# A change to a kernel

A Trainium2 kernel in raw Bass. Each change is traced through the code before it is run; then its result is given, and at the end why.

## The inputs

From the reference program:

~~~python
D_MODEL = 2048
BATCH = 1
SEQ = 512
DEPTH = 1
PLE_DIM = 256
MLA_HEADS = 8
QK_NOPE = 128
QK_ROPE = 64
V_HEAD = 128
Q_LORA = 512
KV_LORA = 256
ROPE_THETA = 10000.0
Q_BLOCK = 128
SGU_GROUPS = 8
SGU_GROUP_DIM = 128
CHUNK = 128
MLA_WIDTH = MLA_HEADS * V_HEAD
SGU_WIDTH = SGU_GROUPS * SGU_GROUP_DIM
MIX_WIDTH = MLA_WIDTH + SGU_WIDTH
OFF_CKV = Q_LORA
OFF_KR = Q_LORA + KV_LORA
OFF_U = OFF_KR + QK_ROPE
OFF_V = OFF_U + SGU_WIDTH
IN_COLS = OFF_V + SGU_WIDTH
PEER_HEADS = 8
PEER_KEYS = 128
PEER_QDIM = 256
PEER_TOPK = 16
N_EXPERTS = PEER_KEYS * PEER_KEYS
EPS = 1e-6
kernel_name = "hymba_mla_sgu_peer_ple_block"
_drawn_inputs = setup_inputs
def setup_inputs(seed: int = 0) -> dict:
    key = jax.random.key(seed)
    ks = iter(jax.random.split(key, 40))
    def nrm(shape, scale):
        return jax.random.normal(next(ks), shape, dtype=jnp.float32) * scale
    def gain(shape):
        return 1.0 + nrm(shape, 0.02)
    L = DEPTH
    x = nrm((BATCH, SEQ, D_MODEL), 1.0)
    p = nrm((DEPTH, BATCH, SEQ, PLE_DIM), 1.0)
    positions = (jax.random.randint(next(ks), (BATCH, 1), 0, 4096, dtype=jnp.int32)
                 + jnp.arange(SEQ, dtype=jnp.int32)[None, :])
    return {
        "x": x,
        "p": p,
        "positions": positions,
        "g_mix": gain((L, D_MODEL)),
        "w_in": nrm((L, D_MODEL, IN_COLS), D_MODEL ** -0.5),
        "g_cq": gain((L, Q_LORA)),
        "w_uq": nrm((L, Q_LORA, MLA_HEADS * (QK_NOPE + QK_ROPE)), Q_LORA ** -0.5),
        "g_ckv": gain((L, KV_LORA)),
        "w_ukv": nrm((L, KV_LORA, MLA_HEADS * (QK_NOPE + V_HEAD)), KV_LORA ** -0.5),
        "g_ln_sgu": gain((L, SGU_GROUPS, SGU_GROUP_DIM)),
        "b_ln_sgu": nrm((L, SGU_GROUPS, SGU_GROUP_DIM), 0.02),
        "w_sgu": nrm((L, SGU_GROUPS, CHUNK, CHUNK), CHUNK ** -0.5),
        "b_sgu": gain((L, SGU_GROUPS, CHUNK)),
        "g_out_attn": gain((L, MLA_WIDTH)),
        "g_out_sgu": gain((L, SGU_WIDTH)),
        "w_out": nrm((L, MIX_WIDTH, D_MODEL), MIX_WIDTH ** -0.5),
        "g_ffn": gain((L, D_MODEL)),
        "w_peer_q": nrm((L, D_MODEL, PEER_HEADS * PEER_QDIM), D_MODEL ** -0.5),
        "peer_k1": nrm((L, PEER_HEADS, PEER_KEYS, PEER_QDIM // 2), (PEER_QDIM // 2) ** -0.5),
        "peer_k2": nrm((L, PEER_HEADS, PEER_KEYS, PEER_QDIM // 2), (PEER_QDIM // 2) ** -0.5),
        "peer_u": nrm((L, N_EXPERTS, D_MODEL), D_MODEL ** -0.5),
        "peer_v": nrm((L, N_EXPERTS, D_MODEL), PEER_HEADS ** -0.5),
        "g_ple": gain((L, D_MODEL)),
        "w_ple_gate": nrm((L, D_MODEL, D_MODEL), D_MODEL ** -0.5),
        "w_ple_proj": nrm((L, PLE_DIM, D_MODEL), PLE_DIM ** -0.5),
        "g_final": gain((D_MODEL,)),
    }
def setup_inputs(seed=0):
    import zlib
    import numpy as np
    out = dict(_drawn_inputs(seed))
    spreads = {}
    factors = {'g_cq': 3.633,
     'g_ckv': 2.765,
     'g_ln_sgu': 23.554,
     'b_ln_sgu': 25.01,
     'b_sgu': 16.718,
     'g_out_attn': 10.805,
     'g_out_sgu': 11.006,
     'g_ffn': 10.756,
     'g_ple': 64.0,
     'g_final': 7.494}
    for name, (base, spread) in spreads.items():
        noise = np.random.default_rng([zlib.crc32(name.encode()), seed]).standard_normal(out[name].shape)
        drawn = base * np.exp(spread * noise) if base else spread * noise
        out[name] = __import__('jax').numpy.asarray(drawn.astype(out[name].dtype))
    for name, factor in factors.items():
        out[name] = (out[name] * factor).astype(out[name].dtype)
    return out
~~~

## The kernel

This version passes the check below. Parts that the changes do not touch are left out, as marked.

~~~python
import math
import concourse.bass as bass
from concourse import mybir
from contextlib import ExitStack, contextmanager
P = 128
T = 512
NT = T // P
D = 2048
KD = D // P
HEADS = 8
ROPE_D = 64
QL, KVL = 512, 256
KQ, KKV = QL // P, KVL // P
SGU_TILES = 8
# ... lines 15 to 27 stand in the diff
BACK = [0, 1, 2, 3]
WIDE = 2048 // GROUP
HEAD_U = 3
ROUTE_U = HEAD_U * HEADS
ADDS_FIRST = 132
FIRST_PICK, LAST_PICK = ROUTE_U + 4, KEYS - GROUP - 2
U_PICKS, LATE = 70, 4
FIRST_SLOT = 2
def u_step(c):
    if c > KEYS - GROUP:
        return 2 * (U_PICKS - LATE) + min(c - KEYS + GROUP, 2 * LATE)
    return (min(max(c, FIRST_PICK), LAST_PICK) - FIRST_PICK) * 2 * (U_PICKS - LATE) // (LAST_PICK - FIRST_PICK)
def v_step(g, q):
    slots = GROUP * (NGROUPS - 1) - FIRST_SLOT
    return 2 * U_PICKS + max(0, GROUP * g + q - FIRST_SLOT) * 2 * (PICKS - U_PICKS) // slots
ROW_AT, ROW_USED, ROW_TURN = [], [], []
for _j in range(PICKS):
    _at = _j % 3 if _j < U_PICKS - LATE else 2 if _j < U_PICKS else 3 + _j % 2
    ROW_USED.append(max([j for j in range(_j) if ROW_AT[j] == _at], default=-1))
    ROW_TURN.append(1 + ROW_AT.count(_at))
    ROW_AT.append(_at)
# ... lines 49 to 92 left out
class Steps:
    def __init__(self, eng, sem):
        self.eng, self.sem, self.base, self.k = eng, sem, 0, 0
    def did(self, ins):
        ins.then_inc(self.sem, 1)
        self.k += 1
    def settle(self):
        self.eng.wait_ge(self.sem, self.base + self.k)
# ... lines 101 to 108 left out
def trunk_layer(nc, a, stream, out, gates_dram, pre_dram):
    F, R, U32, I32 = mybir.dt.float32, mybir.dt.float32r, mybir.dt.uint32, mybir.dt.int32
    ACT = mybir.ActivationFunctionType
    ALU = mybir.AluOpType
    AX = mybir.AxisListType.X
    base = (nc.sbuf_base + 31) // 32 * 32
    KB = 1024
    def at(name, shape, dt, offset):
        return nc.alloc_sbuf_tensor_at(name, [P] + shape, dt, offset=base + offset)
    H0, A0, RING0, W0, M0, C0 = 0, 32 * KB, 96 * KB, 144 * KB, 176 * KB, 192 * KB
    hT = at("hT", [KD, T], F, H0)
# ... lines 120 to 149 left out
    rows = [at(f"rows{i}", [2, D], F, o) for i, o in enumerate((W0, W0 + 16 * KB, W0 + 32 * KB, A0, A0 + 16 * KB))]
    gain_row = at("gain_row", [D], F, W0 + 24 * KB)
    b_rep = at("b_rep", [KD, P], F, W0 + 16 * KB)
    b_early = at("b_early", [KD, T], F, A0)
    b_acc = at("b_acc", [KD, P], F, A0 + 48 * KB)
# ... lines 155 to 184 left out
    tmp = [at(f"tmp{i}", [T], F, C0 + 2 * KB * i) for i in range(2)]
    sq = [at(f"sq{i}", [T], F, C0 + (4 + 2 * i) * KB) for i in range(2)]
    gates_r = at("gates_r", [NT, P], F, C0)
    idx_d = at("idx_d", [NTD, P], U32, C0 + 2 * KB)
    idx_s = at("idx_s", [P], U32, C0 + 2 * KB + 1536)
    pre_in = [at(f"pre_in{i}", [TD], F, C0 + 2 * KB * i) for i in range(2)]
    gate_in = [at(f"gate_in{i}", [TD], F, C0 + 4 * KB + 1536 * i) for i in range(2)]
    ut = [at(f"ut{i}", [TD], F, C0 + 7 * KB + 1536 * i) for i in range(2)]
    ssum = at("ssum", [T], F, C0 + 8 * KB)
    rstd = at("rstd", [T], F, C0 + 10 * KB)
# ... lines 195 to 204 stand in the diff
    pick_w = at("pick_w", [P], F, C0 + 13 * KB + 512)
    ones = at("ones", [P], F, C0 + 14 * KB)
    gains = at("gains", [NGAINS], F, C0 + 14 * KB + 512)
    smax = at("smax", [32], F, C0 + 14 * KB + 864)
    nbias = at("nbias", [32], F, C0 + 14 * KB + 992)
    rsum = at("rsum", [32], F, C0 + 14 * KB + 1120)
    rinv = at("rinv", [32], F, C0 + 14 * KB + 1248)
    idx_e = at("idx_e", [P], U32, C0 + 14 * KB + 864)
    held = at("held", [1], F, C0 + 14 * KB + 1376)
    rtok = at("rtok", [NT], F, C0 + 14 * KB + 1408)
    tok_base = at("tok_base", [NT], F, C0 + 14 * KB + 1440)
    zeros = at("zeros", [256], F, H0 + 31 * KB)
    ctx = ExitStack()
    with ctx:
        ps = ctx.enter_context(nc.psum_tensor("ps", [P, 8, 512], F))
        def sem(name):
            return ctx.enter_context(nc.semaphore(name))
# ... lines 222 to 257 left out
        gates_added = [sem(f"gates_added{i}") for i in range(2)]
        gates_loaded = [sem(f"gates_loaded{i}") for i in range(2)]
        gelu_done, act_gated, act_whi, act_wlo, h_acc, h_seeded = (
            sem("gelu_done"), sem("act_gated"), sem("act_whi"), sem("act_wlo"), sem("h_acc"), sem("h_seeded"))
# ... lines 262 to 270 stand in the diff
        sig_done, h_gated = sem("sig_done"), sem("h_gated")
        row_summed, row_mean, row_root, row_diag, row_spread = (
            sem("row_summed"), sem("row_mean"), sem("row_root"), sem("row_diag"), sem("row_spread"))
        out_ready, out_stored = sem("out_ready"), sem("out_stored")
        block = ctx.enter_context(nc.Block())
        a_tok = ps[:, 0:4, :].rearrange("p b (c d) -> p (b c) d", c=4)
        def rstd_of(name):
            return {"cq": rstdL, "ckv": rstdL, "sgu": rstdB}.get(name, rstd)
# ... lines 279 to 294 left out
        def _(sp):
            def load(n, src, parity):
# ... lines 297 to 301 left out
                sp.dma_start(raw[parity][:, :], src).then_inc(raw_loaded[parity], 16)
            sp.dma_start(raw[0][:, 0:1024], stream["v"][0, :, 0:1024]).then_inc(first_loaded, 16)
            sp.dma_start(gains[:, :], a["gains"]).then_inc(gains_loaded, 16)
            for i in range(8):
                sp.dma_start(hT[:, 2 * i:2 * i + 2, :], a["x"][:, 2 * i:2 * i + 2, :]).then_inc(x_loaded[i], 16)
# ... lines 307 to 338 left out
            for c in range(KEYS - GROUP, KEYS):
                load(nu + c, stream["pu"][c, :, :], c % 2)
                if c == KEYS - GROUP:
                    for b in range(2):
                        sp.wait_ge(gates_added[b], 16 * NTD * TOPK * HEADS // 2)
                    sp.wait_ge(b_loaded, 32 * SETS)
# ... lines 345 to 379 left out
            for half in range(2):
                t = slice(256 * half, 256 * half + 256)
                for i in range(4):
                    sp.wait_ge(out_ready, 16 * half + 4 * i + 4)
                    sp.dma_start(out[:, 4 * i:4 * i + 4, t], hT[:, 4 * i:4 * i + 4, t]).then_inc(out_stored, 16)
            sp.wait_ge(out_stored, 16 * 8)
# ... lines 386 to 391 stand in the diff
                                    base=0, pattern=[[-1, P]], channel_multiplier=1).then_inc(causal_built, 1)
            for dst, src in ((ident[:, :], a["consts"][:, 0:128]), (iota[:, :], a["consts"][:, 128:128 + TOPK])):
                pool.dma_start(dst, src).then_inc(consts_loaded, 16)
            pool.dma_start(tok_base[:, :], a["consts"][:, 386:390]).then_inc(consts_loaded, 16)
            pool.wait_ge(act_lo, 8)
            pool.dma_start(wsT[:, :, :], a["ws"]).then_inc(rows_loaded, 16)
            pool.dma_start(sgu_rows[:, :, :, :].rearrange("p a b c -> p (a b c)"),
                           a["rows"].partition_broadcast(P)).then_inc(rows_loaded, 16)
# ... lines 400 to 409 left out
            fills = -(-KEYS * TD // 2048)
            for i in range(fills):
                if i >= 2:
                    pool.wait_ge(gates_zeroed[i % 2], 16 * (i // 2))
                w = min(2048, KEYS * TD - 2048 * i)
                pool.dma_start(blank[:, 2048 * i:2048 * i + w].rearrange("p (a b) -> p a b", b=256),
                               zeros[:, :].unsqueeze(1).to_broadcast([P, w // 256, 256])).then_inc(gates_zeroed[i % 2], 16)
# ... lines 417 to 424 left out
            for i in (3, 0, 1, 2):
                if i == 0:
                    pool.wait_ge(score_done, HEADS * NT)
                pool.dma_start(hT[:, 4 * i:4 * i + 4, :], a["x"][:, 4 * i:4 * i + 4, :]).then_inc(x_again, 16)
# ... lines 429 to 433 left out
            def add_gates(n):
                h, r = divmod(n, NTD * TOPK)
                t, k = divmod(r, TOPK)
                if r == 0:
                    pool.wait_ge(routed, h + 1)
                    if h >= 1:
                        pool.wait_ge(gates_added[(h - 1) % 2], 16 * NTD * TOPK * ((h + 1) // 2))
                c = h * TOPK + k
                m = min(P, TD - t * P)
                pool.indirect_dma_start(
                    out=gates_flat, out_offset=bass.IndirectOffsetOnAxis(ap=idx_d[0:m, t, c:c + 1], axis=0),
                    in_=gates_r[0:m, t, c:c + 1], in_offset=None, compute_op=ALU.add).then_inc(gates_added[h % 2], 16)
            added = ADDS_FIRST
# ... lines 447 to 463 stand in the diff
                nc.gpsimd.tensor_tensor(pre_in[b][:, :], pre_in[b][:, :], gate_in[b][:, :], ALU.mult).then_inc(act_gated, 1)
            for j in range(U_PICKS - LATE + 1):
                gather(j)
                if j >= 1:
                    for n in range(added, min(added + 4, HEADS * NTD * TOPK)):
                        add_gates(n)
                        added = n + 1
            assert added == HEADS * NTD * TOPK
            for c in range(GROUP):
                apply_gates(c, c % 2)
# ... lines 474 to 486 stand in the diff
            def hi(n, parity, used, late=0):
                if isinstance(n, int):
                    at_n = raw_at(n)
# ... lines 490 to 496 left out
            def square(name, k, src):
# ... lines 498 to 500 left out
                A(sq[k0(k) % 2][:, :], src, ACT.Square).then_inc(sq_ready, 1)
            def root(name):
                act.wait_ge(mean_ready, NORMS[name] + 1)
                dst = rstd_of(name)
                A(dst[:, :], dst[:, :], ACT.Sqrt).then_inc(root_ready, 1)
# ... lines 506 to 508 left out
            def gain_hi(name, k):
                A(aH[:, k, :], hT[:, k, :], ACT.Copy, scale=gain(name, k)).then_inc(act_hi, 1)
# ... lines 511 to 533 left out
            A(causalR[:, :], rstd[:, 0:P], ACT.Copy).then_inc(consts_ready, 1)
# ... lines 535 to 597 left out
            for s in range(2):
                n = S0["ukv"] + s
                hi(n + 1, (n + 1) % 2, CUM[n - 1])
                for m in range(8):
                    act.wait_ge(tile_done, CUM[n - 1] + m + 1)
                    dst = kT[:, m, :] if s == 0 else vA[:, m % 4, 512 * (m // 4):512 * (m // 4) + 512]
                    A(dst, ps[:, 4 + m % 4, :], ACT.Copy).then_inc(kv_copied, 1)
# ... lines 605 to 649 left out
            def mixed_square(i, j):
                act.wait_ge(h_mixed, 2 * i + j + 1)
                act.wait_ge(sq_added, N_SQ["ffn"] - 1 + 2 * i + j)
                A(sq[j][:, :], hT[:, 2 * i + j, :], ACT.Square).then_inc(sq_ready, 1)
# ... lines 654 to 707 left out
            for r in range(4):
                act.wait_ge(b_tok_done, r + 1)
                A(b_early[:, 4 * r:4 * r + 4, TA:T], ps[:, r, :].rearrange("p (a b) -> p a b", a=4), ACT.Copy).then_inc(b_tok_early, 1)
# ... lines 711 to 715 left out
            def weight_hi(c, j, b, src):
                act.wait_ge(act_gated, c + 1)
                A(actH[b][:, j, 0:TD], src[:, :], ACT.Copy).then_inc(act_whi, 1)
            u_beat(ROUTE_U, 0, nu + ROUTE_U, 0)
            gate_exps(HEADS - 1)
            for r in range(4):
                act.wait_ge(tok_done_h, r + 1)
                A(hT[:, 4 * r:4 * r + 4, TA:T], ps[:, r, :].rearrange("p (a b) -> p a b", a=4), ACT.Copy).then_inc(tok_copied, 1)
            u_beat(ROUTE_U + 1, 1, nu + ROUTE_U + 1, 0)
            def weigh_pick(j):
                act.wait_ge(dot_done, j + 1)
                if j < A_PICKS:
                    d, w, g = dots[:, j:j + 1], pick_w[:, j:j + 1], gates_r[:, NTD, j:j + 1]
                else:
                    i = j - A_PICKS
                    d, w, g = dots_b[:, i:i + 1], pick_wb[:, i:i + 1], gates_b[:, i:i + 1]
                A(d, d, ACT.Gelu_apprx_tanh).then_inc(dot_gelu, 1)
                act.wait_ge(dot_gelu, j + 1)
                if j == A_PICKS:
                    act.wait_ge(b_loaded, 32 * SETS)
                A(w, d, ACT.Copy, scale=g).then_inc(pick_weighed, 1)
# ... lines 737 to 745 stand in the diff
                    act.wait_ge(routed, HEADS)
                if 0 <= c - ROUTE_U - 6 < SETS:
                    bring_set(c - ROUTE_U - 6)
# ... lines 749 to 758 left out
            def seed(v):
                k = v % KD
                act.wait_ge(h_acc, v - 3)
                A(ps[:, 4 + k % 4, 0:TD], hT[:, k, 0:TD], ACT.Copy).then_inc(h_seeded, 1)
            def unload(v):
# ... lines 764 to 766 left out
                A(hT[:, k, 0:TD], ps[:, 4 + k % 4, 0:TD], ACT.Copy).then_inc(h_acc, 1)
# ... lines 768 to 772 left out
            def v_beat(g, q, b, m, i, tail=False):
                hi(nv + GROUP * g + q + 1, (q + 1) % 2, CUM[m + q - 1] + 4 * GROUP * i)
                turn(KD * g + 2 * q - 1)
                if isinstance(g, int) and (g, q) == (0, 0):
                    gelu(KEYS - 1, 1)
                    store_chunk(KEYS - 1, 1)
                    act.wait_ge(b_tok_early, 4)
                    A(b_tok[:, :, :], b_early[:, :, TA:T], ACT.Copy).then_inc(b_tok_ready, 1)
# ... lines 781 to 793 left out
            for q in range(GROUP):
                v_beat(g, q, 1, nv + GROUP * g, 0, tail=True)
                if q == 1:
                    for r in range(4):
                        act.wait_ge(back_done, r + 1)
                        A(hT[:, 4 * r:4 * r + 4, TA:T], ps[:, BACK[r], :].rearrange("p (a b) -> p a b", a=4),
                          ACT.Copy).then_inc(back_copied, 1)
                    act.wait_ge(back_copied, 4)
                if q == 5:
# ... lines 803 to 809 stand in the diff
                    gain_hi("ple", k)
            act.wait_ge(h_acc, 16 * g + KD)
            square("ple", KD - 1, hT[:, KD - 1, :])
            gain_hi("ple", KD - 1)
# ... lines 814 to 821 left out
            def gate_tile(i, j):
# ... lines 823 to 829 left out
                A(sq[j][:, :], hT[:, 2 * i + j, :], ACT.Square).then_inc(sq_ready, 1)
# ... lines 831 to 837 left out
            for half in range(2):
                t = slice(256 * half, 256 * half + 256)
                for j in range(2):
# ... lines 841 to 845 left out
                    A(sq[j][:, t], hT[:, 14 + j, t], ACT.Square).then_inc(sq_ready, 1)
                row_root_of(2 + half, slice(2 * half, 2 * half + 2))
        @block.vector
        def _(dve):
# ... lines 850 to 853 left out
            def lo(n, parity):
                dve.wait_ge(hi_ready, n + 1)
                src = raw[raw_at(n) if isinstance(n, int) else parity]
                V.tensor_tensor(wL[parity][:, :], src[:, :], wH[parity][:, :].bitcast(F), ALU.subtract).then_inc(lo_ready, 1)
            def add_square(name, k, first=False, par=None):
# ... lines 859 to 865 left out
                else:
                    dve.wait_ge(sq_added, n)
                    V.tensor_tensor(ssum[:, :], ssum[:, :], s[:, :], ALU.add).then_inc(sq_added, 1)
            def mean_of(name, width, bank):
                dst = rstd_of(name)
                dve.wait_ge(sum_done, NORMS[name] + 1)
                V.tensor_scalar(dst[:, :], ps[:, bank, :], 1.0 / width, EPS, ALU.mult, ALU.add).then_inc(mean_ready, 1)
            def row_mean_of(n, width, bank, t):
                dve.wait_ge(row_summed, n)
                V.tensor_scalar(rtok[:, t], ps[:, bank, t], 1.0 / width, EPS, ALU.mult, ALU.add).then_inc(row_mean, 1)
            def row_inverse(n, t, diag=diag):
# ... lines 877 to 880 left out
                V.tensor_tensor(diag[:, t, :], ident[:, :].unsqueeze(1).to_broadcast([P, count, P]),
                                rtok[:, t].unsqueeze(2).to_broadcast([P, count, P]), ALU.mult).then_inc(row_diag, 1)
            def inverse_root(name, width, bank):
                mean_of(name, width, bank)
                dst = rstd_of(name)
                dve.wait_ge(root_ready, NORMS[name] + 1)
                V.reciprocal(dst[:, :], dst[:, :]).then_inc(rstd_ready, 1)
                dve.wait_ge(rstd_ready, NORMS[name] + 1)
            def gain_lo(name, k):
                dve.wait_ge(act_hi, N_SC[name] + k + 1)
                V.scalar_tensor_tensor(aL[:, k, :], hT[:, k, :], gain(name, k), aH[:, k, :].bitcast(F),
                                       ALU.mult, ALU.subtract).then_inc(act_lo, 1)
# ... lines 893 to 924 left out
            def layer_norm(t):
# ... lines 926 to 943 left out
                V.tensor_tensor(v, v, sgu_rows[:, 2, :, :].rearrange("p a b -> p (a b)"), ALU.add).then_inc(v_ready, 1)
            for j in range(7):
# ... lines 946 to 950 left out
                V.tensor_tensor(cT[:, j, :], ps[:, 6 + j % 2, :], rstd[:, :], ALU.mult).then_inc(c_copied, 1)
                if j < 4:
                    add_square("cq", j, first=j == 0)
            def angle(dst, quarter):
# ... lines 955 to 960 left out
                src = tmp[0]
                for part in two_pi_parts():
                    st.did(V.scalar_tensor_tensor(dst[:, :], tmp[1][:, :], -part, src[:, :], ALU.mult, ALU.add))
                    st.settle()
                    src = dst
                st.did(V.tensor_scalar(dst[:, :], dst[:, :], quarter * 2 * PI, PI_BELOW, ALU.add, ALU.min))
                st.settle()
                V.tensor_scalar(dst[:, :], dst[:, :], -PI_BELOW, None, ALU.max).then_inc(angle_ready, 1)
            def scale_latent(name, k0, count):
                for k in range(count):
                    V.scalar_tensor_tensor(cT[:, k0 + k, :], cT[:, k0 + k, :], gain(name, k), rstdL[:, :],
                                           ALU.mult, ALU.mult).then_inc(c_scaled, 1)
            for m in range(8):
# ... lines 974 to 1000 left out
                V.tensor_tensor(mixT[:, 8 + m, :], ps[:, 4 + m % 2, :], rstd[:, :], ALU.mult).then_inc(u_scaled, 1)
            for s in range(3):
# ... lines 1003 to 1009 left out
                for g in range(4 * s, 4 * s + 4):
# ... lines 1011 to 1021 left out
                    V.tensor_tensor(mixT[:, 8 + g, :], mixT[:, 8 + g, :], tmp[g % 2][:, :], ALU.mult).then_inc(sgu_ready, 1)
# ... lines 1023 to 1025 left out
            def rope(j, src, dst):
# ... lines 1027 to 1030 left out
                V.tensor_tensor(dst, tmp[0][:, :], tmp[1][:, :], ALU.add).then_inc(rope_ready, 1)
# ... lines 1032 to 1054 left out
            def attn_low(h):
                dve.wait_ge(attn_hi, h + 1)
                V.scalar_tensor_tensor(aL[:, h, :], mixT[:, h, :], gain("attn", h), aH[:, h, :].bitcast(F),
                                       ALU.mult, ALU.subtract).then_inc(attn_lo, 1)
            ITEMS = HEADS * NT
            for n in range(ITEMS + 1):
                if n == 8:
                    lo(S0["out"] + 1, 1)
                if n < ITEMS:
# ... lines 1064 to 1067 left out
                    V.tensor_scalar(nbias[:, n:n + 1], smax[:, n:n + 1], -SCALE, None, ALU.mult).then_inc(nbias_ready, 1)
                if n >= 1:
# ... lines 1070 to 1074 left out
                    V.tensor_scalar(prob[m % 2][:, 0:w], prob[m % 2][:, 0:w], rinv[:, m:m + 1], None, ALU.mult).then_inc(p_ready, 1)
# ... lines 1076 to 1079 left out
                if 0 <= n - 9 < SGU_TILES:
                    g = n - 9
                    V.scalar_tensor_tensor(mixT[:, 8 + g, :], mixT[:, 8 + g, :], gain("sgu", g), rstdB[:, :],
                                           ALU.mult, ALU.mult).then_inc(sgu_scaled, 1)
# ... lines 1084 to 1103 left out
            def residual(i, j, split=True):
# ... lines 1105 to 1107 left out
                V.tensor_tensor(tmp[j][:, :], ps[:, 2 + j, :], rstdB[:, :], ALU.mult).then_inc(mix_scaled, 1)
                dve.wait_ge(mix_scaled, 2 * i + j + 1)
                V.tensor_tensor(tmp[j][:, :], tmp[j][:, :], ps[:, j, :], ALU.add).then_inc(mix_summed, 1)
                dve.wait_ge(mix_summed, 2 * i + j + 1)
                V.tensor_tensor(hT[:, 2 * i + j, :], hT[:, 2 * i + j, :], tmp[j][:, :], ALU.add).then_inc(h_mixed, 1)
# ... lines 1113 to 1179 left out
            def pair_indices(h):
# ... lines 1181 to 1186 left out
                V.tensor_tensor(gate_e[:, :, :], best[:, :, :], best[:, :, 0:1].to_broadcast([P, NT, TOPK]),
                                ALU.subtract).then_inc(gate_sub, 1)
                st.settle()
                st.did(V.tensor_single_scalar(best_k[:, 0, :, :], best_at[:, :, :], 4, ALU.logical_shift_right))
                st.did(V.tensor_single_scalar(best_k[:, 1, :, :], best_at[:, :, :], 15, ALU.bitwise_and))
                st.settle()
                st.did(V.tensor_copy(best_kf[:, :, :, :], best_k[:, :, :, :]))
                st.settle()
            def index_of(s):
                m3 = match[:, :, :, :].rearrange("p t a b -> p (t a) b")
                st.did(V.tensor_tensor(m3, iota[:, 0:TOPK].unsqueeze(1).to_broadcast([P, NT * TOPK, TOPK]),
                                       best_kf[:, s, :, :].rearrange("p t k -> p (t k)").unsqueeze(2)
                                       .to_broadcast([P, NT * TOPK, TOPK]), ALU.is_equal))
                st.settle()
                st.did(V.tensor_tensor(match[:, :, :, :], match[:, :, :, :],
                                       top_atf[:, s, :, :].unsqueeze(2).to_broadcast([P, NT, TOPK, TOPK]), ALU.mult))
                st.settle()
                st.did(V.tensor_reduce(one_of[:, s, :, :], match[:, :, :, :], AX, ALU.add))
                st.settle()
            def route_head(h):
                index_of(1)
                expert = one_of[:, 0, :, :]
                st.did(V.scalar_tensor_tensor(expert, expert, float(KEYS), one_of[:, 1, :, :], ALU.mult, ALU.add))
                st.settle()
                st.did(V.tensor_copy(idx_s[:, bass.ts(h, TOPK)], one_of[:, 0, NTD, :]))
                st.did(V.tensor_copy(idx_e[:, bass.ts(h, TOPK)], one_of[:, 0, NTD - 1, :]))
                st.did(V.scalar_tensor_tensor(idx_d[:, :, bass.ts(h, TOPK)], one_of[:, 0, 0:NTD, :], float(TD),
                                              tok_base[:, 0:NTD].unsqueeze(2).to_broadcast([P, NTD, TOPK]), ALU.mult, ALU.add))
                dve.wait_ge(gate_exp, h + 1)
                st.did(V.reduce_sum(gate_sum[:, :], gate_e[:, :, :], AX))
                st.settle()
                st.did(V.reciprocal(gate_inv[:, :], gate_sum[:, :]))
                st.settle()
                V.tensor_tensor(gates_r[:, :, bass.ts(h, TOPK)], gate_e[:, :, :],
                                gate_inv[:, :].unsqueeze(2).to_broadcast([P, NT, TOPK]), ALU.mult).then_inc(routed, 1)
                dve.wait_ge(routed, h + 1)
            def scale_chunk(uc, b, tiles):
                dve.wait_ge(tile_done, tiles)
                if not (isinstance(uc, int) and uc < 2):
# ... lines 1226 to 1239 stand in the diff
                uc = HEAD_U * h
                at_n = lambda j: CUM[m + j] + 2 * HS * i
                if not first:
                    scale_chunk(uc - 1, chunk_at(b, -1), at_n(-1))
# ... lines 1244 to 1288 left out
            dve.wait_ge(tok_copied, 4)
            V.scalar_tensor_tensor(a_tok, hT[:, :, TA:T], rtok[:, NTD:NTD + 1],
                                   gain_row[:, :].rearrange("p (a b) -> p a b", a=KD), ALU.mult, ALU.mult).then_inc(a_tok_ready, 1)
            dve.wait_ge(a_tok_ready, 1)
# ... lines 1293 to 1298 stand in the diff
                else:
                    act_of, d = b_tok[:, :, :], dots_b[:, j - A_PICKS:j - A_PICKS + 1]
                r3 = rows[ROW_AT[j]][:, 0, :].rearrange("p (a b) -> p a b", a=KD)
# ... lines 1302 to 1307 stand in the diff
                if j < A_PICKS:
                    V.scalar_tensor_tensor(hT[:, :, TA:T], v3, pick_w[:, j:j + 1], hT[:, :, TA:T],
                                           ALU.mult, ALU.add).then_inc(pick_done, 1)
                elif j == A_PICKS:
                    V.tensor_scalar(b_acc[:, :, :], v3, pick_wb[:, 0:1], None, ALU.mult).then_inc(pick_done, 1)
                else:
                    V.scalar_tensor_tensor(b_acc[:, :, :], v3, pick_wb[:, j - A_PICKS:j - A_PICKS + 1], b_acc[:, :, :],
                                           ALU.mult, ALU.add).then_inc(pick_done, 1)
# ... lines 1316 to 1320 left out
            def weight_lo(c, j, b, src):
                dve.wait_ge(act_whi, c + 1)
                V.tensor_tensor(actL[b][:, j, 0:TD], src[:, :], actH[b][:, j, 0:TD].bitcast(F), ALU.subtract).then_inc(act_wlo, 1)
            def accumulate(k, tiles):
                dve.wait_ge(tile_done, tiles)
                h = hT[:, k, 0:TD]
                V.tensor_tensor(h, h, ps[:, 4 + k % 4, 0:TD], ALU.add).then_inc(h_acc, 1)
# ... lines 1328 to 1369 left out
            for q in range(GROUP):
# ... lines 1371 to 1375 left out
                    dve.wait_ge(p_hi, 1)
                    V.tensor_tensor(pL[:, :, :], pRaw[:, :, :], pH[:, :, :].bitcast(F), ALU.subtract).then_inc(p_lo, 1)
                if q == 0:
                    dve.wait_ge(h_acc, 16 * g)
# ... lines 1380 to 1388 stand in the diff
            accumulate(15, CUM[nv + GROUP * NGROUPS - 1])
            square_split(14)
            square_split(15)
            lo(S0["proj"] + 1, 1)
# ... lines 1393 to 1395 left out
            def gated(i, j, first=False):
# ... lines 1397 to 1403 left out
                V.tensor_tensor(tmp[j][:, :], ps[:, j, :], rstd[:, :], ALU.mult).then_inc(g_scaled, 1)
                dve.wait_ge(sig_done, m + 1)
                st.did(V.tensor_tensor(tmp[j][:, :], tmp[j][:, :], projT[:, m, :], ALU.mult))
                st.settle()
                V.tensor_tensor(hT[:, m, :], hT[:, m, :], tmp[j][:, :], ALU.add).then_inc(h_gated, 1)
# ... lines 1409 to 1416 left out
            def half_scaled(half, j):
# ... lines 1418 to 1420 left out
                V.tensor_tensor(tmp[j][:, t], ps[:, 2 * half + j, t], rstd[:, t], ALU.mult).then_inc(g_scaled, 1)
            def half_gated(half, j):
# ... lines 1423 to 1425 left out
                st.did(V.tensor_tensor(tmp[j][:, t], tmp[j][:, t], projT[:, 14 + j, t], ALU.mult))
                st.settle()
                V.tensor_tensor(hT[:, 14 + j, t], hT[:, 14 + j, t], tmp[j][:, t], ALU.add).then_inc(h_gated, 1)
            def half_square(half, j):
# ... lines 1430 to 1433 left out
                V.tensor_tensor(ssum[:, t], ssum[:, t], sq[j][:, t], ALU.add).then_inc(sq_added, 1)
            def final(half, tiles):
# ... lines 1436 to 1438 left out
                for k in tiles:
                    V.scalar_tensor_tensor(hT[:, k, t], hT[:, k, t], gain("final", k), ps[:, 7 - half, t],
                                           ALU.mult, ALU.mult).then_inc(out_ready, 1)
# ... lines 1442 to 1462 left out
        def _(pe):
            mm = nc.tensor.matmul
# ... lines 1465 to 1468 left out
            def norm_sum(name, bank):
                pe.wait_ge(sq_added, N_SQ[name] + {"cq": 4, "ckv": 2, "sgu": 8, "attn": 8}.get(name, 16))
                mm(ps[:, bank, :], ones[:, :], ssum[:, :], start=True, stop=True).then_inc(sum_done, 1)
# ... lines 1472 to 1550 left out
            def swap(j, src):
                mm(ps[:, 2 + j % 2, :], perm[:, :], src, start=True, stop=True).then_inc(swap_done, 1)
# ... lines 1553 to 1607 left out
            for n in range(ITEMS + 3):
                if n < ITEMS:
# ... lines 1610 to 1621 left out
                    mm(ps[:, n % 3, t], identR[:, :], causalR[:, :], start=False, stop=True).then_inc(score_done, 1)
# ... lines 1623 to 1694 left out
            def head_slots(h, b, first=False, last=False):
# ... lines 1696 to 1707 left out
                for s in range(1, HEAD_U):
                    if last and s == HEAD_U - 1:
                        pe.wait_ge(rep_ready, 1)
                        pe.wait_ge(pq_copied, 2 * HEADS)
                        pe.wait_ge(tops_done, HEADS - 1)
                        for k in range(KD):
                            ins = nc.tensor.transpose(ps[:, k // 4, (k % 4) * P:(k % 4 + 1) * P], b_rep[:, k, :], ident[:, :])
                            if k % 4 == 3:
                                ins.then_inc(b_tok_done, 1)
# ... lines 1717 to 1725 left out
            for k in range(KD):
                if k % 4 == 0:
                    pe.wait_ge(b_tok_early, k // 4 + 1)
                ins = nc.tensor.transpose(ps[:, k // 4, (k % 4) * P:(k % 4 + 1) * P], hT[:, k, TA:T], ident[:, :])
# ... lines 1730 to 1735 left out
            def v_slot(n, parity, g, q, b, first=False):
                seeded = 0 < g < NGROUPS - 1
                pe.wait_ge(lo_ready, n + 1)
                for m in range(2):
# ... lines 1740 to 1749 left out
                    for c in range(GROUP):
# ... lines 1751 to 1753 left out
                        ins = three(ps[:, 4 + k % 4, 0:TD], wH[parity][:, w], wL[parity][:, w], actH[b][:, c, 0:TD], actL[b][:, c, 0:TD],
# ... lines 1755 to 1764 left out
            for q in range(GROUP):
                v_slot(nv + GROUP * (NGROUPS - 1) + q, q % 2, NGROUPS - 1, q, 1)
                if q == 0:
                    pe.wait_ge(pick_done, PICKS)
                    for k in range(KD):
                        ins = nc.tensor.transpose(ps[:, BACK[k // 4], (k % 4) * P:(k % 4 + 1) * P], hT[:, k, TA:T], ident[:, :])
# ... lines 1771 to 1780 stand in the diff
                n = S0["proj"] + s
                pe.wait_ge(lo_ready, n + 1)
                for m in range(8):
# ... lines 1784 to 1791 left out
                if s == 0:
                    pe.wait_ge(back_copied, 4)
# ... lines 1794 to 1819 left out
def kernel(**inputs):
# ... lines 1821 to 1836 left out
    arrays = {
# ... lines 1838 to 1840 left out
        "gains": np.concatenate([cols(v[k].reshape(-1)) for k in ("g_mix", "g_ffn", "g_ple", "g_final", "g_out_attn", "g_out_sgu", "g_cq", "g_ckv")], axis=1),
        "rows": np.concatenate([v[k].reshape(1, 1024) for k in ("b_sgu", "g_ln_sgu", "b_ln_sgu")], axis=1),
        "ws": v["w_sgu"][0].transpose(2, 0, 1),
        "keys": np.stack([v["peer_k1"][0], v["peer_k2"][0]], axis=1).transpose(3, 0, 1, 2),
        "s_v": w_in[:, off_v:].reshape(4, 4, P, 2, 512).transpose(3, 0, 2, 1, 4).reshape(8, P, 2048),
        "s_u": tiles(w_in[:, off_u:off_v]),
        "s_c": tiles(np.concatenate([w_in[:, :off_kr], kr, kr], axis=1)),
        "s_uq": wide(np.concatenate([uq[:, :, :128].reshape(QL, -1), uq[:, :, 128:].reshape(QL, -1)], axis=1), 512),
        "s_ukv": wide(np.concatenate([ukv[:, :, :128].reshape(KVL, -1), ukv[:, :, 128:].reshape(KVL, -1)], axis=1), 1024),
        "s_out": tiles(v["w_out"][0]),
        "s_pq": tiles(v["w_peer_q"][0]),
# ... lines 1852 to 1857 stand in the diff
    }
    half = ROPE_D // 2
    consts = np.zeros((P, 390), np.float32)
    consts[:, 0:128] = np.eye(P, dtype=np.float32)
# ... lines 1862 to 1875 left out
    gates = nc.dram_tensor("gates", (KEYS * KEYS, TD), mybir.dt.float32, kind="Internal").ap()
    out = nc.dram_tensor("out", (P, KD, T), mybir.dt.float32, kind="ExternalOutput").ap()
    pre = nc.dram_tensor("pre", (KEYS, P, TD), mybir.dt.float32, kind="Internal").ap()
# ... lines 1879 to 1881 left out
~~~

## The check

Each version is built for the chip and then run in the instruction-level simulator with its race detector on. The run must end, and the outputs must be finite and agree with the reference within bounds. A version can fail by a data race, a semaphore race, a deadlock, NaN or inf, wrong values, a read of memory that it has not written, or a refusal by the build. The simulator fills memory that was never written with NaN and refuses most reads of bytes that still belong to an earlier tile.

## Change 1, to the kernel above

~~~diff
--- before.py
+++ after.py
@@ -15,13 +15,14 @@
 TOPK = 16
 KEYS = 128
 EPS = 1e-6
-BT = 32
+BT = 42
 TA = T - P
 TD = TA - BT
 NTD = NT - 1
 SETS = P // BT
 A_PICKS = HEADS * TOPK
-B_PICKS = A_PICKS // SETS
+B_PICKS = -(-A_PICKS // SETS)
+SPAN = SETS * BT
 PICKS = A_PICKS + B_PICKS
 GROUP = 8
 NGROUPS = KEYS // GROUP
@@ -195,10 +196,10 @@
     ident = at("ident", [P], F, C0 + 12 * KB)
     iota = at("iota", [TOPK], F, C0 + 12 * KB + 512)
     idx_b = at("idx_b", [B_PICKS], U32, C0 + 12 * KB + 576)
-    gates_b = at("gates_b", [B_PICKS], F, C0 + 14 * KB + 1472)
-    dots_b = at("dots_b", [B_PICKS], F, C0 + 12 * KB + 704)
-    pick_wb = at("pick_wb", [B_PICKS], F, C0 + 14 * KB + 1600)
-    sel = at("sel", [BT], F, C0 + 14 * KB + 1728)
+    gates_b = at("gates_b", [B_PICKS], F, C0 + 12 * KB + 768)
+    dots_b = at("dots_b", [B_PICKS], F, C0 + 14 * KB + 1472)
+    pick_wb = at("pick_wb", [B_PICKS], F, C0 + 14 * KB + 1664)
+    sel = at("sel", [BT], F, C0 + 14 * KB + 864)
     identR = at("identR", [P], R, C0 + 13 * KB)
     causalR = at("causalR", [P], R, C0 + 13 * KB + 512)
     dots = at("dots", [P], F, C0 + 13 * KB)
@@ -262,9 +263,10 @@
         gain_row_loaded, tok_done_h, tok_copied, a_tok_ready = (
             sem("gain_row_loaded"), sem("tok_done_h"), sem("tok_copied"), sem("a_tok_ready"))
         row_landed = [sem(f"row_landed{i}") for i in range(5)]
+        v_row_landed = [sem(f"v_row_landed{i}") for i in range(2)]
         dot_done, dot_gelu, pick_weighed, pick_done = sem("dot_done"), sem("dot_gelu"), sem("pick_weighed"), sem("pick_done")
-        b_loaded, rep_ready, b_tok_done, b_tok_early, b_tok_ready = (
-            sem("b_loaded"), sem("rep_ready"), sem("b_tok_done"), sem("b_tok_early"), sem("b_tok_ready"))
+        b_cleared, b_loaded, rep_ready, b_tok_done, b_tok_early, b_tok_ready = (
+            sem("b_cleared"), sem("b_loaded"), sem("rep_ready"), sem("b_tok_done"), sem("b_tok_early"), sem("b_tok_ready"))
         sel_ready, b_sum_done, b_added = sem("sel_ready"), sem("b_sum_done"), sem("b_added")
         back_done, back_copied = sem("back_done"), sem("back_copied")
         p_loaded, p_hi, p_lo, proj_copied = sem("p_loaded"), sem("p_hi"), sem("p_lo"), sem("proj_copied")
@@ -386,6 +388,8 @@
         @block.gpsimd
         def _(pool):
             nc.gpsimd.memset(ones[:, :], 1.0).then_inc(ones_ready, 1)
+            nc.gpsimd.memset(idx_b[:, :], 0).then_inc(b_cleared, 1)
+            nc.gpsimd.memset(gates_b[:, :], 0.0).then_inc(b_cleared, 1)
             nc.gpsimd.memset(rstd[:, 0:P], 0.0).then_inc(pool_step, 1)
             pool.wait_ge(pool_step, 1)
             nc.gpsimd.affine_select(out=rstd[:, 0:P], in_=rstd[:, 0:P], compare_op=ALU.is_ge, fill=-1e30,
@@ -447,17 +451,30 @@
             for n in range(added):
                 add_gates(n)
             pool.wait_ge(a_tok_ready, 1)
+            def ids_of(j):
+                return idx_s[:, j:j + 1] if j < A_PICKS else idx_b[:, j - A_PICKS:j - A_PICKS + 1]
             def gather(j):
+                if ROW_USED[j] >= 0:
+                    pool.wait_ge(pick_done, ROW_USED[j] + 1)
+                pool.indirect_dma_start(
+                    out=rows[ROW_AT[j]][:, :, :].rearrange("p a d -> p (a d)"), out_offset=None, in_=a["uv_rows"],
+                    in_offset=bass.IndirectOffsetOnAxis(ap=ids_of(j), axis=0)).then_inc(row_landed[ROW_AT[j]], 16)
+            def gather_u(j):
                 if j == U_PICKS:
                     pool.wait_ge(b_tok_ready, 1)
                 if j == A_PICKS:
                     pool.wait_ge(b_loaded, 32 * SETS)
                 if ROW_USED[j] >= 0:
+                    pool.wait_ge(dot_done, ROW_USED[j] + 1)
+                pool.indirect_dma_start(
+                    out=rows[ROW_AT[j]][:, 0, :], out_offset=None, in_=a["u_rows"],
+                    in_offset=bass.IndirectOffsetOnAxis(ap=ids_of(j), axis=0)).then_inc(row_landed[ROW_AT[j]], 16)
+            def gather_v(j):
+                if ROW_USED[j] >= 0:
                     pool.wait_ge(pick_done, ROW_USED[j] + 1)
-                ids = idx_s[:, j:j + 1] if j < A_PICKS else idx_b[:, j - A_PICKS:j - A_PICKS + 1]
                 pool.indirect_dma_start(
-                    out=rows[ROW_AT[j]][:, :, :].rearrange("p a d -> p (a d)"), out_offset=None, in_=a["uv_rows"],
-                    in_offset=bass.IndirectOffsetOnAxis(ap=ids, axis=0)).then_inc(row_landed[ROW_AT[j]], 16)
+                    out=rows[ROW_AT[j]][:, 1, :], out_offset=None, in_=a["v_rows"],
+                    in_offset=bass.IndirectOffsetOnAxis(ap=ids_of(j), axis=0)).then_inc(v_row_landed[ROW_AT[j] - 3], 16)
             def apply_gates(c, b):
                 pool.wait_ge(pre_loaded[b], (c - b) * 8 + 16)
                 pool.wait_ge(gates_loaded[b], (c - b) * 8 + 16)
@@ -474,13 +491,17 @@
                 if c % 2 == 0 and U_PICKS - LATE + 1 + c // 2 < U_PICKS:
                     gather(U_PICKS - LATE + 1 + c // 2)
             for j in range(U_PICKS, U_PICKS + 2):
-                gather(j)
+                gather_u(j)
+                gather_v(j)
             for g in range(NGROUPS - 1):
                 for q in range(GROUP):
                     apply_gates(GROUP * (g + 1) + q, q % 2)
                     for o in range(v_step(g, q), v_step(g, q + 1)):
-                        if o % 2 == 1 and o // 2 + 2 < PICKS:
-                            gather(o // 2 + 2)
+                        if o // 2 + 2 < PICKS:
+                            if o % 2 == 0:
+                                gather_u(o // 2 + 2)
+                            else:
+                                gather_v(o // 2 + 2)
         @block.scalar
         def _(act):
             A = nc.scalar.activation
@@ -737,9 +758,12 @@
             at_b = TD - (NTD - 1) * P
             def bring_set(i):
                 dst = slice(i * BT, (i + 1) * BT)
-                src = slice(i * B_PICKS, (i + 1) * B_PICKS)
-                act.dma_start(idx_b[dst, :], idx_e[at_b:P, src]).then_inc(b_loaded, 16)
-                act.dma_start(gates_b[dst, :], gates_r[at_b:P, NTD - 1, src]).then_inc(b_loaded, 16)
+                src = slice(i * B_PICKS, min((i + 1) * B_PICKS, A_PICKS))
+                n = src.stop - src.start
+                if i == 0:
+                    act.wait_ge(b_cleared, 2)
+                act.dma_start(idx_b[dst, 0:n], idx_e[at_b:P, src]).then_inc(b_loaded, 16)
+                act.dma_start(gates_b[dst, 0:n], gates_r[at_b:P, NTD - 1, src]).then_inc(b_loaded, 16)
             for c in range(ROUTE_U + 2, KEYS - GROUP):
                 u_beat(c, c % 2, nu + c, 0)
                 if c == ROUTE_U + 6:
@@ -803,7 +827,7 @@
                     act.wait_ge(p_loaded, 16)
                     A(pH[:, :, :], pRaw[:, :, :], ACT.Copy).then_inc(p_hi, 1)
                 if q == 2:
-                    act.wait_ge(b_added, 1)
+                    act.wait_ge(b_added, 2)
                 for k in ((), (), (0, 1, 2, 3, 4))[q] if q < 3 else (2 * q - 1, 2 * q):
                     act.wait_ge(h_acc, 16 * g + k + 1)
                     square("ple", k, hT[:, k, :])
@@ -1226,14 +1250,14 @@
                     dve.wait_ge(pre_stored[b], (uc - b) * 8)
                 V.tensor_tensor(ut[b][:, :], ps[:, 6 + b, 0:TD], rstd[:, 0:TD], ALU.mult).then_inc(chunk_scaled, 1)
             def spread_tokens():
-                r4 = b_rep[:, :, :].rearrange("p k (r t) -> p k r t", t=BT)
+                r4 = b_rep[:, :, 0:SPAN].rearrange("p k (r t) -> p k r t", t=BT)
+                if SPAN < P:
+                    st.did(V.tensor_scalar(b_rep[:, :, SPAN:P], hT[:, :, TD:TD + P - SPAN], 0.0, None, ALU.mult))
                 st.did(V.tensor_tensor(r4, hT[:, :, TD:TA].unsqueeze(2).to_broadcast([P, KD, SETS, BT]),
                                        gains[:, GAINS["ffn"]:GAINS["ffn"] + KD].unsqueeze(2).unsqueeze(3)
                                        .to_broadcast([P, KD, SETS, BT]), ALU.mult))
-                V.tensor_reduce(sel[:, :], ident[:, :].rearrange("p (r t) -> p t r", t=BT), AX, ALU.add).then_inc(sel_ready, 1)
-                st.settle()
-                r3 = b_rep[:, :, :].rearrange("p k (r t) -> p (k r) t", t=BT)
-                V.tensor_tensor(r3, r3, rstd[:, TD:TA].unsqueeze(1).to_broadcast([P, KD * SETS, BT]), ALU.mult).then_inc(rep_ready, 1)
+                st.settle()
+                V.tensor_tensor(r4, r4, rstd[:, TD:TA].unsqueeze(1).unsqueeze(2).to_broadcast([P, KD, SETS, BT]), ALU.mult).then_inc(rep_ready, 1)
             HS = 2 + HEAD_U
             def retrieve(h, b, i, m, first=False):
                 n = S0["head"] + HS * h
@@ -1293,6 +1317,8 @@
             def dot(j):
                 dve.wait_ge(row_landed[ROW_AT[j]], 16 * ROW_TURN[j])
                 if j == A_PICKS:
+                    dve.wait_ge(b_loaded, 32 * SETS)
+                    V.tensor_reduce(sel[:, :], ident[:, 0:SPAN].rearrange("p (r t) -> p t r", t=BT), AX, ALU.add).then_inc(sel_ready, 1)
                     dve.wait_ge(b_tok_ready, 1)
                 if j < A_PICKS:
                     act_of, d = a_tok, dots[:, j:j + 1]
@@ -1302,6 +1328,8 @@
                 V.scalar_tensor_tensor(r3, r3, 1.0, act_of, ALU.mult, ALU.mult, accum_out=d).then_inc(dot_done, 1)
             def add_row(j):
                 dve.wait_ge(pick_weighed, j + 1)
+                if j >= U_PICKS:
+                    dve.wait_ge(v_row_landed[ROW_AT[j] - 3], 16 * ROW_TURN[j])
                 if j >= 1:
                     dve.wait_ge(pick_done, j)
                 v3 = rows[ROW_AT[j]][:, 1, :].rearrange("p (a b) -> p a b", a=KD)
@@ -1380,9 +1408,11 @@
                 elif q >= 2:
                     if q == 2:
                         dve.wait_ge(b_sum_done, 1)
-                        V.tensor_tensor(hT[:, :, TD:TA], hT[:, :, TD:TA],
-                                        ps[:, BACK[0], 0:KD * BT].rearrange("p (k t) -> p k t", t=BT), ALU.add).then_inc(b_added, 1)
-                        dve.wait_ge(b_added, 1)
+                        for r in range(2):
+                            ks = slice(8 * r, 8 * r + 8)
+                            V.tensor_tensor(hT[:, ks, TD:TA], hT[:, ks, TD:TA],
+                                            ps[:, BACK[r], 0:8 * BT].rearrange("p (k t) -> p k t", t=BT), ALU.add).then_inc(b_added, 1)
+                        dve.wait_ge(b_added, 2)
                     for k in range(0 if q == 2 else 2 * q - 2, 2 * q):
                         square_split(k)
                 accumulate(2 * q, CUM[m - 1] + 1)
@@ -1771,10 +1801,10 @@
                         if k % 4 == 3:
                             ins.then_inc(back_done, 1)
                 if q == 1:
-                    pe.wait_ge(back_copied, 1)
+                    pe.wait_ge(back_copied, 2)
                     pe.wait_ge(sel_ready, 1)
                     for k in range(KD):
-                        ins = mm(ps[:, BACK[0], k * BT:(k + 1) * BT], b_acc[:, k, :], sel[:, :], start=True, stop=True)
+                        ins = mm(ps[:, BACK[k // 8], k % 8 * BT:(k % 8 + 1) * BT], b_acc[:, k, :], sel[:, :], start=True, stop=True)
                     ins.then_inc(b_sum_done, 1)
             pe.wait_ge(p_lo, 1)
             for s in range(2):
@@ -1852,6 +1882,8 @@
         "s_pu": v["peer_u"][0].reshape(KEYS, KEYS, KD, P).transpose(1, 3, 2, 0).reshape(KEYS, P, 2048),
         "s_pv": v["peer_v"][0].reshape(KEYS, NGROUPS, GROUP, GROUP, WIDE).transpose(1, 3, 0, 2, 4).reshape(KEYS, P, 2048),
         "uv_rows": np.concatenate([v["peer_u"][0], v["peer_v"][0]], axis=1),
+        "u_rows": v["peer_u"][0],
+        "v_rows": v["peer_v"][0],
         "ffn_row": v["g_ffn"].reshape(1, D),
         "s_proj": wide(v["w_ple_proj"][0], 1024),
         "s_gate": tiles(v["w_ple_gate"][0]),
~~~

### Trace

1. Hunks, in order.
   - Constants: `BT` 32→42, giving TD=342, SETS=3, `B_PICKS`=43, SPAN=126, PICKS=171.
   - SBUF: `gates_b`, `dots_b`, `pick_wb`, `sel` move; `idx_b` grows.
   - Semaphores: `v_row_landed[0..1]` and `b_cleared` are new.
   - Pool: two memsets at the start. Gathers for j≥70 split into `gather_u` and `gather_v`, with a new loop.
   - ACT: `bring_set` takes a ragged last set; the `b_added` wait becomes 2.
   - DVE: `spread_tokens` writes 126 columns plus 2 zero ones; `sel` is made in `dot(128)`; `add_row` waits for the v half; two adds from PSUM.
   - PE: waits `back_copied` 2 and writes banks 0 and 1.
   - Host: `u_rows`, `v_rows`.

2. Layout, as offsets in C0. `idx_b` is 12K+576..748 and `gates_b` is 12K+768..940, with `identR` next at 12K+1024. `tok_base` ends at 14K+1456; `dots_b` is 1472..1644 and `pick_wb` 1664..1836, where the old top was 1856. The printed tiles do not collide there. The one printed overlap is `sel` 864..1032 over `idx_e` 864..1376, plus the attention scalars.

3. Can `sel` destroy `idx_e` before it is copied? The readers of `idx_e` are the ACT DMAs in `bring_set`. Two DMAs for each of 3 sets give 6·16=96, and `dve.wait_ge(b_loaded, 32 * SETS)` is 96, directly before the `tensor_reduce`. Only the full sum passes, so every copy has landed. The writes of `idx_e` are on DVE itself and settled in `route_head`. The wait orders the overlap.

4. Is any byte of `idx_b` or `gates_b` unwritten when read? Sets write partitions 0:42, 42:84, 84:126. Columns are 0:43, 43:86, then 86:128 with n=42. This leaves partitions 126..127 and column 42 of partitions 84..125. The Pool memsets fill them with index 0 and gate 0. ACT waits `b_cleared` 2 before its first copy, so the clear cannot land over the loaded values. Sources are `at_b:P` = 342-256 = 86..127, 42 rows, matching the destination. Padding gathers row 0, which is finite, and weighs it by zero. Whether an unprinted early tile shares these bytes is in left-out lines 120 to 149 and 155 to 184; no printed line shows one.

5. `b_rep`: the reshape of 0:126 is 3 by 42. The remainder 126:128 gets `hT[:, :, 342:344]` times 0.0. Both are counted in `st` and settled before the multiply by `rstd`, whose increment is `rep_ready`. PE transposes all 128 columns only after `rep_ready`, so no column is stale. Is the four-dimensional multiply legal? It has three free dims, 16, 3, 42; the first multiply already has the same count with a broadcast in the middle. The broadcast of `rstd` as 0,0,1 steps needs no more dims than that one.

6. Token algebra: partition i·42+t takes token t with picks 43i onward. `sel` from `ident[:, 0:126]` sums r=0..2, so column t has ones at t, t+42, t+84. Rows 126 and 127 are zero. Each output column of a matmul therefore sums the three partial rows of one token.

7. Other sizes from TD: 128·342=43776. Fills are 22 as before; the last is w=43776-43008=768, three groups of 256. In `add_gates` the last tile has m=86. The largest index is 16383·342+341, about 5.6 million, below 2^24, exact in fp32. The `added` assertion still ends at 384. A moving width of 342 fits one bank.

8. Gathers. For j=70 and 71 rows 3 and 4 are first used, so `ROW_USED` is -1; `gather_u(70)` waits `b_tok_ready`, and `gather_v(70)` follows that wait on Pool, so `b_early` under rows 3 and 4 has been copied. `v_step` runs from 140 to 140+118·202//118=342. o=140 gives `gather_u(72)`, waiting `dot_done` 71; o=141 gives `gather_v(72)`, waiting `pick_done` 71. A middle o=256 gives u(130) after `dot_done` 129. The last used are o=336 and 337, for j=170; o=338 onward is barred by `< PICKS`.

9. Can the u half be overwritten while read? `add_row` reads only index 1 of `rows`, and `dot` reads and writes only index 0. `dot_done` releases the u half, `pick_done` the v half. Can two DMAs share a semaphore in flight? `row_landed[3]` for j=72 is issued after dot 70, which waited for 16; the v counter is guarded likewise by `add_row`. `ROW_TURN[72]`=2 demands 32 on each. One transfer is in flight per semaphore, as the Trainium skill's DMA page asks.

10. Deadlock: Pool issues the gated chunk of the slot before its gather waits. Dot 71 needs u(71), issued before the loop; u(72) needs only dot 70. u(73) follows v(72), which needs add 70, whose v row is already issued. At j=128 `b_loaded` comes from ACT DMAs in the u phase. The order inside DVE's own turn is left out; the printed two-pick lead leaves no cycle.

11. PSUM: 16 tokens groups of 42 are 672 columns, more than a bank, and the code places 8·42=336 in bank 0 and 336 in bank 1. PE waits `back_copied` 2, so ACT has read both banks. ACT may still read banks 2 and 3, which are other banks. DVE waits `b_sum_done`, raised on the last matmul; matmuls complete in order per the Trainium skill's TensorE page. Both adds increment `b_added`; DVE and ACT wait for 2. Could proj matmuls overwrite bank 1 before the add? PE waits `p_lo`, which needs `p_hi`, issued by ACT after its `b_added` wait at q=2. That chain closes it.

12. `sel` is now later than before: dot 128 precedes `pick_done` 171, which PE meets at q=0, before `sel_ready` at q=1. The new arrays keep expert rows of 2048 values, matching each half row. How inputs are declared is left out, as is the total of semaphores; three more are added.

13. Forecast: no printed line yields a fault. The riskiest new access is the reuse of `idx_e` bytes by `sel`, closed by the `b_loaded` wait for 96; next is the split row buffer, closed by `dot_done` and `pick_done`. What remains is an unseen early alias of the cleared bytes. A pass is expected.

Verdict before the run: it passes the check (chance of passing: 80 in 100).

### Result

The version passed the check. It also gave the right result on a Trainium2 chip.

## Why change 1 passed

A near version read memory that it had not written, or went out of bounds:

~~~text
RuntimeError: Attempt to read data for sbuf tensor idx_b_144 (id: 101) accessed memory that's potentially conflicting with
  - idx_b_clear_145 (line 118, 
~~~

From that version to this one:

~~~diff
--- before.py
+++ after.py
@@ -197,5 +197,4 @@
     iota = at("iota", [TOPK], F, C0 + 12 * KB + 512)
     idx_b = at("idx_b", [B_PICKS], U32, C0 + 12 * KB + 576)
-    idx_b_clear = at("idx_b_clear", [B_PICKS], F, C0 + 12 * KB + 576)
     gates_b = at("gates_b", [B_PICKS], F, C0 + 12 * KB + 768)
     dots_b = at("dots_b", [B_PICKS], F, C0 + 14 * KB + 1472)
@@ -390,5 +389,5 @@
         def _(pool):
             nc.gpsimd.memset(ones[:, :], 1.0).then_inc(ones_ready, 1)
-            nc.gpsimd.memset(idx_b_clear[:, :], 0.0).then_inc(b_cleared, 1)
+            nc.gpsimd.memset(idx_b[:, :], 0).then_inc(b_cleared, 1)
             nc.gpsimd.memset(gates_b[:, :], 0.0).then_inc(b_cleared, 1)
             nc.gpsimd.memset(rstd[:, 0:P], 0.0).then_inc(pool_step, 1)
~~~

The weakest place is the padding of `idx_b`. `bring_set` fills partitions 0 to 125, and its last set only columns 0 to 41. Partitions 126 and 127, and column 42 of partitions 84 to 125, get their value from the clear alone. The gathers for picks 128 to 170 pass whole 128-partition columns of `idx_b` as offsets, so they read that padding.

`nc.gpsimd.memset(idx_b[:, :], 0).then_inc(b_cleared, 1)` writes it under the tensor's own name, and `act.wait_ge(b_cleared, 2)` orders both clears before the copies.

The near version cleared the same bytes as `idx_b_clear`, a second F tensor at the same offset. Its message names the read tensor `idx_b` and the conflicting `idx_b_clear`. The printed part does not name the reading instruction; it is likely `gather_u(128)`, the first read of partitions 126 and 127.

The deciding rule comes from the check's text and the message: most reads of bytes that still belong to another tensor are refused. Float 0.0 and integer 0 have the same bits, so the near version would likely give the same indices on a chip; not run. The version here gave the right result on the chip.

The trace in hindsight. Step 4 decided it: it lists the unwritten partitions and column, names the Pool memsets as their writer and finds the `b_cleared` wait. It does not stress that the clear uses the name `idx_b`, which is the very point where the near version failed. Steps 2, 4, 10 and 12 leave early aliases, the order of DVE's turn, input declarations and the semaphore total to left-out lines. Step 11 shows the wait chain, but the banks of the proj matmuls are not printed. The pass settles the early alias for the check, as well as the build and the absence of a hang; the chip result confirms the values.

To carry over. When a change adds padding that only a clear fills, list the bytes that later copies leave untouched, then check that the clear writes them through the same tensor that the gather reads and is ordered before the copies.
